# A change to a kernel

A Trainium2 kernel in raw Bass. Each change is traced through the code before it is run; then its result is given, and at the end why.

## The inputs

From the reference program:

~~~python
D_MODEL = 1024
BATCH = 1
SEQ = 256
DEPTH = 1
GRID_W = 64
CTX_LEN = 256
HEAD_DIM = 64
N_Q_HEADS = 8
N_KV_HEADS = 2
Q_PER_KV = N_Q_HEADS // N_KV_HEADS
ATTN_WIDTH = N_Q_HEADS * HEAD_DIM
KV_WIDTH = N_KV_HEADS * HEAD_DIM
WINDOW = 128
BLOCK = 128
ROPE_BASE = 10000.0
ROPE_PAIRS = HEAD_DIM // 4
CONV_WIDTH = D_MODEL // 2
CONV_K = 3
PEER_HEADS = 8
PEER_KEY_DIM = 256
PEER_N_KEYS = 128
PEER_N_EXPERTS = PEER_N_KEYS * PEER_N_KEYS
PEER_TOPK = 16
PEER_CHUNK = 128
N_MOD = 6
EPS = 1e-6
NEG_INF = -1e30
PROJ_SIZES = (ATTN_WIDTH, KV_WIDTH, KV_WIDTH, CONV_WIDTH, CONV_WIDTH, CONV_WIDTH, D_MODEL, D_MODEL)
PROJ_WIDTH = sum(PROJ_SIZES)
PROJ_SPLITS = tuple(int(s) for s in np.cumsum(PROJ_SIZES)[:-1])
KV_START = ATTN_WIDTH
KV_END = ATTN_WIDTH + 2 * KV_WIDTH
DEPTH_2 = 2
N_HEADS = 16
N_KV_HEADS_2 = 4
ROT_DIM = HEAD_DIM // 4
ROPE_THETA = 500000.0
MOBA_BLOCK = 256
MOBA_TOPK = 3
MOBA_QCHUNK = 32
D_FF = 2816
CONV_W = 3
N_A = DEPTH_2 // 2
N_B = DEPTH_2 - N_A
def setup_inputs(seed=0):
    out = dict(first_inputs(seed))
    for name, value in second_inputs(seed + 1).items():
        if name != "x":
            out[name + "_2"] = value
    return out
def setup_inputs(seed=0):
    import zlib
    import numpy as np
    out = dict(_drawn_inputs(seed))
    spreads = {}
    factors = {'attn_sink': 8.0,
     'attn_norm_2': 8.0,
     'kv_norm_2': 8.0,
     'sinks_b_2': 61.225,
     'ffn_norm_2': 4.712,
     'conv_b_2': 8.0,
     'final_norm_2': 8.316}
    for name, (base, spread) in spreads.items():
        noise = np.random.default_rng([zlib.crc32(name.encode()), seed]).standard_normal(out[name].shape)
        drawn = base * np.exp(spread * noise) if base else spread * noise
        out[name] = jnp.asarray(drawn.astype(out[name].dtype))
    for name, factor in factors.items():
        out[name] = (out[name] * factor).astype(out[name].dtype)
    return out
~~~

## The kernel

This version passes the check below. Parts that the changes do not touch are left out, as marked.

~~~python
from contextlib import ExitStack
import numpy as np
import concourse.bass as bass
from concourse import mybir
F32 = mybir.dt.float32
F32R = mybir.dt.float32r
U32 = mybir.dt.uint32
I32 = mybir.dt.int32
ALU = mybir.AluOpType
ACT = mybir.ActivationFunctionType
AX = mybir.AxisListType
P = 128
# ... lines 13 to 16 left out
HD = 64
# ... lines 18 to 23 left out
W_IN_CHUNKS = [2, 0, 1] + list(range(3, 17))
# ... lines 25 to 83 left out
def shape_constants():
    c = np.zeros((P, C_END), np.float32)
    c[:, C_IDENT:C_IDENT + P] = np.eye(P)
    for m in range(P):
        d, base = m % HD, m - m % HD
        quarter, half = HD // 4, HD // 2
        first = (d % half) < quarter
# ... lines 91 to 100 left out
        where = (t // 64 if d < half else t % 64).astype(np.float32)
# ... lines 102 to 118 left out
        self.before = 0
# ... lines 120 to 133 left out
def build(nc, a, out):
    ctx = ExitStack()
    with ctx:
# ... lines 137 to 157 left out
        (wlow,) = over(("wlow", [P, SLOTS, CHUNK], F32R))
        wring = sb("wring", [P, SLOTS, CHUNK])
# ... lines 160 to 203 left out
        banks = ctx.enter_context(nc.psum_tensor("banks", [P, 8, 512], F32))
# ... lines 205 to 248 left out
        scaled, h_ready = sem("scaled"), sem("h_ready")
        kv_made, kv_read = sem("kv_made"), sem("kv_read")
        proj_made, proj_read = sem("proj_made"), sem("proj_read")
        rot_made, roped = sem("rot_made"), sem("roped")
        dup_made, dup_read = sem("dup_made"), sem("dup_read")
        w_rounded, w_split = sem("w_rounded"), sem("w_split")
# ... lines 255 to 294 left out
        def attention_plan(which):
            heads, each = ((HEADS_1, 2), (HEADS_2, 4), (HEADS_2, 4))[which]
            plan = dict(groups=[], which=which)
            for half in range(heads // 8):
                for qb in range(TB):
                    for first in range(8 * half, 8 * half + 8, each):
                        blocks = 4 if which == 0 else qb + 1
                        heads_in = list(range(first, first + each, 2)) + list(range(first + 1, first + each, 2))
                        g = dict(n=group_count[0], first=first, heads=heads_in, qb=qb, blocks=blocks,
                                 half=half, last=first + each == 8 * half + 8)
# ... lines 305 to 307 left out
                        g["sink0"] = (8 * half, None, 8 + 8 * half)[which]
                        plan["groups"].append(g)
# ... lines 310 to 312 left out
                plan.update(q=q2, k=lambda h: k2[:, h // 2, :], v=v2, vcol=lambda h: h * HD, o=o2)
            else:
                plan.update(q=q2, k=lambda h: kdup2[:, h // 4, :], v=v2, vcol=lambda h: (h // 4) * HD, o=o2)
            groups = plan["groups"]
            for i in range(len(groups) + 4):
                if 1 <= i <= len(groups):
                    g = groups[i - 1]
                    g["quads"] = []
                    for _ in range(len(g["heads"]) * g["blocks"] // 4):
                        g["quads"].append((quad_count[0], quad_count[1]))
                        quad_count[0] += 1
                        quad_count[1] += 1
                if 3 <= i < len(groups) + 3 and groups[i - 3]["last"]:
                    g = groups[i - 3]
                    g["finish"], g["finish_quad"] = finish_count[0], quad_count[0]
                    finish_count[0] += 1
                    quad_count[0] += 1
            plan["quads_end"] = quad_count[0]
            return plan
        plans = [attention_plan(n) for n in range(3)]
        every_group = [g for plan in plans for g in plan["groups"]]
        for g in every_group:
            done = [f["finish"] for f in every_group if f["last"] and f["n"] < g["n"] and f["bank"] == g["bank"]]
            g["finish_before"] = done[-1] if done else None
        finish_quads = [g["finish_quad"] for g in every_group if g["last"]]
        def sinks_before(g):
            return sum(f["last"] and f["sink0"] is not None for f in every_group[:g["n"]])
        def exps_before(g):
            return sum(len(f["heads"]) for f in every_group[:g["n"]])
        def norm_bank(norm):
            return banks[:, (4, 5, 4, 6, 5, 6, 6, 6)[norm], 0:T]
        def normed(norm, tiles=KT):
            return norm * KT // 2 + (tiles + 1) // 2
        proj2 = [[("q", n) for n in range(4)] + [("k", n) for n in range(4)] + [("v", n) for n in range(4)],
                 [("k", 0)] + [("q", n) for n in range(4)] + [("v", 0)]]
        def chunk_of(w, n):
            return w[n * P:(n + 1) * P, :]
        chunks = []
        fills = [0] * SLOTS
        splits = 0
        def add(src, used, kts=KT, split=True):
            nonlocal splits
            slot = len_of_ring[0] % SLOTS
            len_of_ring[0] += 1
            c = dict(src=src, used=used, slot=slot, kts=kts, landed=16 * (fills[slot] + 1))
            fills[slot] += 1
            if split:
                c["split"] = splits
                splits += 1
            chunks.append(c)
            return c
        len_of_ring = [0]
        mod_chunks, in_chunks = [], []
        def add_mods(first, last):
            for p in range(first, last):
                mod_chunks.append(add(chunk_of(a["w_mod"], MODS_PE[p]), (mod_rows, p + 1), split=False))
        def mod_bank(p):
            if p >= ROWS_2:
# ... lines 371 to 377 stand in the diff
        mix_chunks = [add(chunk_of(a["w_mix_out"], i), (mix_made, 9 + i)) for i in range(4)]
        pq_chunks = [add(chunk_of(a["peer_w_q"], i), (pq_made, i + 1), split=False) for i in range(8)]
        add_mods(ROWS_2, ROWS_3)
        proj2_chunks, wo_chunks, ffn_plan = [], [], []
        for l in range(LAYERS):
            if l == 0:
                srcs = [chunk_of(a["w_qkv_a_2"], i) for i in range(12)]
            else:
                srcs = ([chunk_of(a["w_kv_b_2"], 0)] + [chunk_of(a["w_q_b_2"], i) for i in range(4)] +
                        [chunk_of(a["w_kv_b_2"], 1)])
            done = sum(len(c) for c in proj2_chunks)
            proj2_chunks.append([add(src, (proj2_made, done + i + 1)) for i, src in enumerate(srcs)])
            wo_chunks.append([add(chunk_of((a["w_o_a_2"], a["w_o_b_2"])[l], i), (wo_made, 4 * l + i + 1))
                              for i in range(4)])
            first = splits
            up0 = l * 2 * FF_STEPS
            gate = add(chunk_of(a["w_up_2"], up0), (gate_made, l * FF_STEPS + 1))
            value = add(chunk_of(a["w_up_2"], up0 + FF_STEPS), (value_made, l * FF_STEPS + 1))
            slots = [gate["slot"], value["slot"], len_of_ring[0] % SLOTS]
            ffn_plan.append(dict(slots=slots, fills=[fills[slots[0]] - 1, fills[slots[1]] - 1, fills[slots[2]]],
                                 split=first))
            len_of_ring[0] += 2
            fills[slots[0]] += FF_STEPS
            fills[slots[1]] += FF_STEPS - 1
            fills[slots[2]] += FF_STEPS - 1
            splits += 3 * FF_STEPS - 2
        to_split = [c for c in chunks if "split" in c]
        def half_views(slot, kts, tensor):
            v = tensor[:, slot, :].rearrange("p (k n) -> p k n", k=kts)
            if kts == 2:
                return [v[:, j, :] for j in range(2)]
            n = CHUNK // kts // 2
            return [v[:, :, j * n:(j + 1) * n] for j in range(2)]
        def ffn_split(l, kind, i, last=False):
            base = 2 * ffn_plan[l]["split"]
            if kind == "down":
                return base + 4 + 6 * i + (0 if last else 4)
            return base + (0 if kind == "gate" else 2) + (6 * i - 2 if not isinstance(i, int) or i > 0 else 0)
        block = ctx.enter_context(nc.Block())
        @block.sync
        def _(sp):
            held = [None] * SLOTS
            def load(slot, src, used):
                if held[slot] is not None:
                    sp.wait_ge(*held[slot])
                sp.dma_start(wring[:, slot, :], src).then_inc(landed[slot], 16)
                held[slot] = used
            def load_mod(i):
                sp.dma_start(mod_early[i].rearrange("p k n -> p (k n)"), chunk_of(a["w_mod"], i)).then_inc(mod_in[i], 16)
            for i in range(3):
                load_mod(i)
            sp.dma_start(xT[:, :, :].rearrange("p k t -> p (k t)"), a["x"]).then_inc(x_in, 16)
            for i in range(3, MODS_EARLY):
                load_mod(i)
            sp.dma_start(cT[:, :, :].rearrange("p k t -> p (k t)"), a["ctx"]).then_inc(ctx_in, 16)
            at = 0
            while at < SLOTS:
# ... lines 435 to 437 left out
            for l in range(LAYERS + 1):
                while at < len(chunks):
                    c = chunks[at]
                    if c is in_chunks[5]:
                        sp.wait_ge(h_ready, normed(1))
# ... lines 443 to 474 left out
        def _(pe):
            high_low = ((a_high, a_low), (c_high, c_low), (f_high, f_low))
            def passes(dst, w, x, k, first, last, w_moves=False):
                (wh, wl), (xh, xl) = w, x
                for n, (l, r) in enumerate(((wh, xh), (wh, xl), (wl, xh))):
                    if w_moves:
                        l, r = r, l
                    mm = nc.tensor.matmul(dst, l(k), r(k), start=first and n == 0, stop=last and n == 2)
                return mm
            def tile_pair(bank, c, operand, coming=None, only=(0, 1), columns=0):
                for j in only:
                    if columns % 2 == 0:
                        half = j if c["kts"] == KT else columns // 2
                        if j == 0 or c["kts"] == KT:
                            pe.wait_ge(w_split, 2 * c["split"] + half + 1)
                    at = (columns + j) * P
                    wh, wl = (t[:, c["slot"], :].rearrange("p (k n) -> p k n", k=c["kts"])[:, :, at:at + P]
                              for t in (whigh, wlow))
                    for k in range(c["kts"]):
                        if coming is not None and j == only[0] and k % 2 == 0:
                            pe.wait_ge(coming[0], coming[1] + k // 2 + 1)
                        mm = passes(banks[:, bank, j * T:(j + 1) * T],
                                    (lambda k: wh[:, k, :], lambda k: wl[:, k, :]),
                                    (lambda k: operand[0][:, k, :], lambda k: operand[1][:, k, :]),
                                    k, k == 0, k == c["kts"] - 1)
                return mm
# ... lines 501 to 509 left out
            def token_major(dst, c, operand, tb, lo, width):
                for k in range(KT):
                    mm = passes(dst, tuple((lambda k, t=t: t[:, c["slot"], :].rearrange("p (k n) -> p k n", k=KT)
# ... lines 513 to 521 left out
                    if k % 2 == 0:
                        pe.wait_ge(norm_squares, (norms * KT + k) // 2 + 1)
                    mm = nc.tensor.matmul(norm_bank(norms), averaging, src[:, k, :], start=(k == 0),
                                          stop=(k == KT - 1))
                mm.then_inc(norm_sums, 1)
                norms += 1
            def scale_columns(which):
                pe.wait_ge(scale_ready, which + 1)
                for b in range(TB):
                    mm = nc.tensor.matmul(banks[:, 7, b:b + 1], rstd[0:1, 0, b * P:(b + 1) * P], ones[0:1, 0:1],
                                          start=True, stop=True)
                mm.then_inc(rcol_made, 1)
            def mod_turn(p):
                pe.wait_ge(mod_row_read, p + 1)
                for j in range(2):
                    t = 2 * MODS_PE[p] + j
                    mm = nc.tensor.transpose(banks[:, 7, 2 * t:2 * t + 2], mod_row[:, p % 2, j * P:(j + 1) * P],
                                             ident[0:2, 0:2])
                mm.then_inc(mod_made, 1)
            def mod_chunk(p):
                started = p not in (0, ROWS_1, ROWS_2)
                if started and mod_bank(p) == mod_bank(p - 1):
                    mod_turn(p - 1)
                if p < ROWS_1:
                    pe.wait_ge(mod_in[MODS_PE[p]], 16)
                    w = mod_early[MODS_PE[p]]
                else:
                    c = mod_chunks[p - ROWS_1]
                    pe.wait_ge(landed[c["slot"]], c["landed"])
                    w = wring[:, c["slot"], :].rearrange("p (k n) -> p k n", k=KT)
                for k in range(KT):
                    mm = nc.tensor.matmul(banks[0:2, mod_bank(p), WIDE:2 * WIDE], csil[:, k, :], w[:, k, :],
                                          start=(k == 0), stop=(k == KT - 1))
                mm.then_inc(mod_rows, 1)
                if started and mod_bank(p) != mod_bank(p - 1):
                    mod_turn(p - 1)
                if p + 1 in (ROWS_1, ROWS_2, ROWS_3):
                    mod_turn(p)
            def mod_columns(n):
                pe.wait_ge(mod_added, n + 1)
                for j in range(2):
                    t = 2 * MODS_DVE[n] + j
                    for which in range(2):
                        mm = nc.tensor.matmul(banks[:, 7, 2 * t + which:2 * t + which + 1],
                                              mod_sum[:, n, which, j * P:(j + 1) * P], ones[:, 0:1], start=True,
                                              stop=True)
                mm.then_inc(mod_columns_made, 1)
            pe.wait_ge(cond_ready, 1)
            for p in range(ROWS_1):
                mod_chunk(p)
                if p == 1:
                    norm_sum()
                if p == 3:
                    mod_columns(0)
            mod_columns(1)
            pe.wait_ge(norm_squares, KT)
            norm_sum(ctx_squares)
            def key_value(j, half):
                c = in_chunks[0]
                wh, wl = (t[:, c["slot"], :].rearrange("p (k n) -> p k n", k=KT)[:, :, half * P:(half + 1) * P]
                          for t in (whigh, wlow))
                pe.wait_ge(w_split, half + 1)
                for k in range(KT):
                    if k % 2 == 0 and half == 0:
                        pe.wait_ge(h_ready, normed(j, k + 2))
                    mm = passes(banks[:, 3 + 3 * half, j * T:(j + 1) * T], (lambda k: wh[:, k, :], lambda k: wl[:, k, :]),
                                (lambda k: high_low[j][0][:, k, :], lambda k: high_low[j][1][:, k, :]), k, k == 0,
                                k == KT - 1)
                if j == 1:
                    mm.then_inc(kv_made, 1)
            key_value(0, 0)
            key_value(0, 1)
            for i in range(16):
                if i == 1:
                    key_value(1, 0)
                    key_value(1, 1)
                if i >= 3:
                    pe.wait_ge(proj_read, i - 2)
                mm = tile_pair(i % 3, in_chunks[i + 1], high_low[0])
                mm.then_inc(proj_made, 1)
                if i == 3:
                    pe.wait_ge(kv_read, 2)
                    nc.tensor.matmul(banks[:, 3, 0:T], const[:, C_ROT1:C_ROT1 + P], kraw[:, 0:T], start=True,
                                     stop=True).then_inc(rot_made, 1)
                    pe.wait_ge(proj_read, 2)
                    for g in range(2):
                        nc.tensor.matmul(banks[:, 5 + g, :], const[:, C_ROT1:C_ROT1 + P],
                                         q1[:, 2 * g:2 * g + 2, :].rearrange("p k t -> p (k t)"), start=True,
                                         stop=True).then_inc(rot_made, 1)
                if i == 6:
                    pe.wait_ge(roped, 1)
                    for g in range(2):
                        nc.tensor.matmul(banks[:, 3 + g, :], const[:, C_DUP + g * P:C_DUP + (g + 1) * P], kraw,
                                         start=True, stop=True).then_inc(dup_made, 1)
                if i == 8:
                    pe.wait_ge(roped, 2)
                    for b4 in range(4):
                        mm = nc.tensor.transpose(banks[:, 5, b4 * P:(b4 + 1) * P], kv_turned[:, b4 * P:(b4 + 1) * P], ident)
                    mm.then_inc(kv_made, 1)
            def attention(which):
                plan = plans[which]
                groups = plan["groups"]
                def score(g):
                    pair = g["n"] % 2
                    if g["n"] >= 2:
                        pe.wait_ge(score_read, g["n"] - 1)
                    width = g["blocks"] * P
                    each = len(g["heads"]) // 2
                    for j, h in enumerate(g["heads"]):
                        base = (h % 2) * HD
                        at = (j % each) * width
                        mm = nc.tensor.matmul(banks[:, 2 * pair + j // each, at:at + width],
                                              plan["q"][base:base + HD, h // 2, g["qb"] * P:(g["qb"] + 1) * P],
                                              plan["k"](h)[base:base + HD, 0:width], start=True, stop=True)
                    mm.then_inc(score_made, 1)
                def bank_of(quad):
                    if quad >= 2:
                        pe.wait_ge(quad_copied, quad - 1)
                    return 4 + quad % 2
                def turn(g):
                    for n, (quad, _e) in enumerate(g["quads"]):
                        bank = bank_of(quad)
                        for b in range(4):
                            at = 4 * n + b
                            if at % g["blocks"] == 0:
                                pe.wait_ge(exp_ready, exps_before(g) + at // g["blocks"] + 1)
                            mm = nc.tensor.transpose(banks[:, bank, b * P:(b + 1) * P],
                                                     scores[:, g["n"] % 2, at * P:(at + 1) * P], ident)
                        mm.then_inc(quad_turned, 1)
                def weigh(g):
                    blocks = g["blocks"]
                    if g["first"] % 8 == 0 and g["finish_before"] is not None:
                        pe.wait_ge(o_scaled, g["finish_before"] + 1)
                    for n, (quad, e) in enumerate(g["quads"]):
                        pe.wait_ge(quad_copied, quad + 1)
                        for b in range(4):
                            at = 4 * n + b
                            h = g["heads"][at // blocks]
                            kb = at % blocks
# ... lines 661 to 672 left out
                def wo_part(g, half):
                    if half == 0 and g < 3:
                        pe.wait_ge(score_read, groups[len(groups) - 2 + g // 2]["n"] + 1)
                    c = wo_chunks[which - 1][g]
                    for j in range(2):
                        pe.wait_ge(w_split, 2 * c["split"] + j + 1)
                        for k in range(4 * half, 4 * half + 4):
                            for n, (w, x) in enumerate(((whigh, a_high), (whigh, a_low), (wlow, a_high))):
                                mm = nc.tensor.matmul(
                                    banks[:, g, j * T:(j + 1) * T],
                                    w[:, c["slot"], :].rearrange("p (k n) -> p k n", k=KT)[:, k, j * P:(j + 1) * P],
                                    x[:, k, :], start=(half == 0 and j == 0 and k == 0 and n == 0),
# ... lines 685 to 707 left out
            pe.wait_ge(proj_read, 16)
# ... lines 709 to 713 left out
            for n, c in enumerate(out_chunks):
# ... lines 715 to 718 left out
                for j in range(2):
                    if g >= 4:
                        pe.wait_ge(mix_read, g - 3)
                    mm = tile_pair(g % 4, c, high_low[n // 2], columns=2 * j)
# ... lines 723 to 725 left out
            for i, c in enumerate(mix_chunks):
                mm = tile_pair(g % 4, c, high_low[0], (merge_ready, 0) if i == 0 else None)
# ... lines 728 to 731 left out
            def key_scores(h):
# ... lines 733 to 735 left out
                for b in range(TB):
                    for half in range(2):
                        at = (2 * b + half) * P
                        mm = nc.tensor.matmul(banks[:, 4 + h % 2, at:at + P],
                                              peer_q[:, h % 2, half, b * P:(b + 1) * P], keysT[:, 2 * h + half, :],
# ... lines 741 to 776 left out
            for n in range(ROWS):
                b, k = divmod(n, CHOSEN)
                pe.wait_ge(diag_ready, n + 1)
                for half in range(2):
                    mm = nc.tensor.matmul(banks[:, 2 + 2 * b + half, :], diag[:, n % DIAGS, :],
                                          ring[n % RING][:, D + half * 512:D + (half + 1) * 512],
# ... lines 783 to 798 left out
            for l in range(LAYERS):
# ... lines 800 to 811 left out
                for (kind, c), chunk in zip(proj2[l], proj2_chunks[l]):
# ... lines 813 to 817 left out
                    operand = high_low[2 if l == 1 and kind != "q" else 0]
                    if m >= 3:
                        pe.wait_ge(proj2_read, m - 2)
                    if kind == "v":
                        pe.wait_ge(w_split, 2 * chunk["split"] + 2)
# ... lines 823 to 826 left out
                    else:
                        mm = tile_pair(m % 3, chunk, operand, (h_ready, normed(norm, 0)) if norm else None)
# ... lines 829 to 834 left out
                    if kind != "v":
                        pending.append(m)
# ... lines 837 to 850 left out
                def ffn_up(i, first=False):
                    for s, made, taken in ((0, gate_made, gate_taken), (1, value_made, value_taken)):
                        if not (first and l == 0):
                            pe.wait_ge(taken, i + f0)
                        for j in range(2):
                            pe.wait_ge(w_split, ffn_split(l, ("gate", "value")[s], i) + (j + 1))
                            wh, wl = (t[:, slots[s], :].rearrange("p (k n) -> p k n", k=KT)[:, :, j * P:(j + 1) * P]
                                      for t in (whigh, wlow))
                            for k in range(KT):
                                if first and s == 0 and j == 0 and k % 2 == 0:
                                    pe.wait_ge(h_ready, normed((3, 6)[l], k + 2))
# ... lines 862 to 868 left out
                def ffn_down(i, first=False, last=False):
                    pe.wait_ge(ff_ready, i + (f0 + 1))
                    for kk in range(2):
                        pe.wait_ge(w_split, ffn_split(l, "down", i, last) + (kk + 1))
# ... lines 873 to 875 left out
                        for t in range(KT):
                            for n, (w, g) in enumerate(((wh, gh), (wh, gl), (wl, gh))):
# ... lines 878 to 906 left out
        def _(act):
# ... lines 908 to 912 left out
            def copy(dst, src):
                return nc.scalar.activation(dst, src, ACT.Copy)
            def flat(v):
                return v.rearrange("p k t -> p (k t)")
            def round_weights(slot, kts, landed_value):
# ... lines 918 to 920 left out
                for src, dst in zip(half_views(slot, kts, wring), half_views(slot, kts, whigh)):
                    copy(dst, src).then_inc(w_rounded, 1)
# ... lines 923 to 928 left out
            def square(src, ready, count, step=1, dst=hT):
# ... lines 930 to 932 left out
                for g in range(4):
                    act.wait_ge(ready, count + (g + 1) * step)
                    nc.scalar.activation(dst[:, 2 * g:2 * g + 2, :], src[:, 2 * g:2 * g + 2, :],
                                         ACT.Square).then_inc(norm_squares, 1)
                norms += 1
            def sqrt(norm):
                act.wait_ge(norm_sums, norm + 1)
                nc.scalar.activation(root[:, norm % 2, :], norm_bank(norm), ACT.Sqrt,
                                     bias=const[:, C_EPS:C_EPS + 1]).then_inc(norm_root, 1)
            def square_x(norm):
                square(xT, x_part, 0)
                sqrt(norm)
            def round_gained(part, gain, high):
                for g in range(4):
                    act.wait_ge(x_part, part + g + 1)
                    for k in (2 * g, 2 * g + 1):
                        ins = nc.scalar.activation(high[:, k, :], xT[:, k, :], ACT.Copy, scale=gain[:, k:k + 1])
                    ins.then_inc(h_rounded, 1)
            def columns_out(which):
                act.wait_ge(rcol_made, which + 1)
                copy(rcol, banks[:, 7, 0:TB]).then_inc(rcol_read, 1)
            def rows_out(i):
                act.wait_ge(mod_rows, i + 1)
                if i >= 2:
                    act.wait_ge(mod_made, i - 1)
                copy(mod_row[:, i % 2, :], banks[0:2, mod_bank(i), WIDE:2 * WIDE]).then_inc(mod_row_read, 1)
            act.wait_ge(vec_in, 16)
            nc.scalar.activation(csil[:, :, :].rearrange("p k s -> p s k"),
                                 vcol[:, V_C:V_C + 16].rearrange("p (s k) -> p s k", s=2), ACT.Silu).then_inc(cond_ready, 1)
            for p in range(ROWS_1):
                if p == 1:
                    square(xT, x_in, 16, step=0)
                if p == 2:
                    act.wait_ge(ident_in, 16)
                    sqrt(0)
                if p == 5:
                    act.wait_ge(mod_rows, 1)
                    square(cT, ctx_in, 16, step=0, dst=ctx_squares)
                rows_out(p)
            round_next()
            def shift(dst, count, group, which, high=None):
                for k in range(KT):
                    act.wait_ge(scaled, count + k + 1)
                    ins = nc.scalar.activation(dst[:, k, :], dst[:, k, :], ACT.Identity,
                                               bias=mod[:, group * KT + k, which:which + 1])
                    ins.then_inc(shifted_x if high is not None else shifted, 1)
                    if high is not None and k % 2:
                        act.wait_ge(shifted_x, count + k + 1)
                        copy(high[:, k - 1:k + 1, :], dst[:, k - 1:k + 1, :]).then_inc(h_rounded, 1)
            def round_norm(count, src, high):
                for g in range(4):
                    act.wait_ge(scaled, count + 2 * g + 2)
                    copy(high[:, 2 * g:2 * g + 2, :], src[:, 2 * g:2 * g + 2, :]).then_inc(h_rounded, 1)
            shift(hT, 0, 0, 0, a_high)
            round_next()
            sqrt(1)
            shift(cT, KT, 0, 1, c_high)
            round_next()
            dests = [(q1, 0, ACT.Copy), (q1, 1, ACT.Copy)]
            for d in (gb, gc, gu):
                dests += [(d, 0, ACT.Copy), (d, 1, ACT.Copy)]
# ... lines 994 to 1006 stand in the diff
                        copy(kdup1[:, g, :], banks[:, 3 + g, :]).then_inc(dup_read, 1)
                if i == 9:
                    act.wait_ge(kv_made, 3)
                    copy(v1.rearrange("p b n -> p (b n)"), banks[:, 5, :]).then_inc(kv_read, 1)
                    act.wait_ge(angles_ready, 1)
                    nc.scalar.activation(sin2[:, :], tmp[:, 0, 0:T], ACT.Sin)
                    nc.scalar.activation(cos2[:, :], tmp[:, 0, T:2 * T], ACT.Sin).then_inc(tables_ready, 1)
                if i < 14:
                    round_next()
                if i == 10:
                    act.wait_ge(z_made, 1)
                    copy(flat(c_high[:, 0:4, :]), flat(zconv[:, :, :])).then_inc(z_rounded, 1)
            def attention(which):
                plan = plans[which]
                groups = plan["groups"]
                def exps(g):
                    width = g["blocks"] * P
                    act.wait_ge(max_ready, g["n"] + 1)
                    for j, h in enumerate(g["heads"]):
                        part = scores[:, g["n"] % 2, j * width:(j + 1) * width]
                        nc.scalar.activation(part, part, ACT.Exp, bias=lowered[:, g["half"], g["qb"], h % 8:h % 8 + 1],
                                             accum_out=expsum[:, g["half"], g["qb"], h % 8:h % 8 + 1]
                                             ).then_inc(exp_ready, 1)
                    if g["last"] and g["sink0"] is not None:
                        act.wait_ge(sink_shifted, sinks_before(g) + 1)
                        nc.scalar.activation(sinkexp[:, g["half"], g["qb"], :], sinkexp[:, g["half"], g["qb"], :],
                                             ACT.Exp).then_inc(sink_ready, 1)
                def copies(g):
                    for quad, e in g["quads"]:
                        act.wait_ge(quad_turned, quad + 1)
                        if e >= 4:
                            act.wait_ge(pv_made, e - 3)
                        copy(probsT[:, e % 4, :], banks[:, 4 + quad % 2, :]).then_inc(quad_copied, 1)
                def heads_out(g):
                    act.wait_ge(quad_turned, g["finish_quad"] + 1)
                    part = (slice(None), slice(4 * g["half"], 4 * g["half"] + 4), slice(g["qb"] * P, (g["qb"] + 1) * P))
                    copy(plan["o"][part], banks[:, 4 + g["finish_quad"] % 2, :].rearrange("p (t q) -> p t q", t=4)
                         ).then_inc(quad_copied, 1)
                    act.wait_ge(quad_copied, g["finish_quad"] + 1)
                    copy(a_high[part], plan["o"][part]).then_inc(o_rounded, 1)
                for i in range(len(groups) + 4):
                    if i < len(groups):
                        exps(groups[i])
                    if 1 <= i <= len(groups):
                        copies(groups[i - 1])
                    if which == 0:
                        rows_out(ROWS_1 + i)
                    if which > 0 and i == 1:
                        round_next()
                    if 3 <= i < len(groups) + 3 and groups[i - 3]["last"]:
                        heads_out(groups[i - 3])
            attention(0)
            for _ in range(3):
                round_next()
            for g in range(4):
                if g < 2:
                    round_next()
# ... lines 1064 to 1107 left out
            def acc_out(b):
                act.wait_ge(row_used, (b + 1) * CHOSEN)
                for half in range(2):
                    copy(peer_acc[:, b, half * 512:(half + 1) * 512], banks[:, 2 + 2 * b + half, :]
# ... lines 1112 to 1131 left out
            for l in range(LAYERS):
# ... lines 1133 to 1155 left out
                for n, (kind, c) in enumerate(proj2[l]):
# ... lines 1157 to 1174 left out
                if l == 1:
                    act.wait_ge(dup2_made, 4)
                    copy(flat(kdup2[:, :, :]), banks[:, 6:8, :].rearrange("p b n -> p (b n)")).then_inc(dup2_read, 1)
# ... lines 1178 to 1241 left out
        def _(dve):
            step = Steps(dve, dve_step)
            def flat(v):
                return v.rearrange("p k t -> p (k t)")
            V = nc.vector
            def angles():
# ... lines 1248 to 1254 left out
                step.link(V.tensor_scalar(turns, turns, 12582912.0, None, ALU.add))
                step.link(V.tensor_scalar(turns, turns, -12582912.0, None, ALU.add))
                for part in (6.28125, 1.9340515136718750e-3, 1.2556659146e-6):
                    step.link(V.scalar_tensor_tensor(out=ang, in0=turns, scalar=-part, in1=ang, op0=ALU.mult, op1=ALU.add))
# ... lines 1259 to 1261 left out
                V.tensor_scalar(tmp[:, 0, T:2 * T], turns, -1.0, float(np.pi / 2), ALU.mult, ALU.add).then_inc(angles_ready, 1)
            split_next = iter(to_split)
            def low_weights(slot, kts, count):
                for j, (w, high, low) in enumerate(zip(*(half_views(slot, kts, t) for t in (wring, whigh, wlow)))):
                    dve.wait_ge(w_rounded, count + (j + 1))
                    V.tensor_tensor(low, w, high.bitcast(F32), ALU.subtract).then_inc(w_split, 1)
            def low_next():
                c = next(split_next, None)
                if c is not None:
                    low_weights(c["slot"], c["kts"], 2 * c["split"])
            def low_pair(dst, src, high):
                return V.tensor_tensor(dst, src, high.bitcast(F32), ALU.subtract)
# ... lines 1274 to 1276 left out
            def scale(dst, src, i, gain, ready, pairs=None, norm=None):
                def low(g):
                    dve.wait_ge(h_rounded, normed(norm, 2 * g + 2))
                    sl = slice(2 * g, 2 * g + 2)
                    low_pair(pairs[1][:, sl, :], dst[:, sl, :], pairs[0][:, sl, :]).then_inc(h_ready, 1)
                for k in range(KT):
                    V.scalar_tensor_tensor(out=dst[:, k, :], in0=src[:, k, :], scalar=gain[:, k:k + 1],
# ... lines 1284 to 1288 left out
            def low_gained(norm, gain, high, low):
                for g in range(4):
# ... lines 1291 to 1294 left out
                    ins.then_inc(h_ready, 1)
            def modulation(first, last):
                bias = vcol[:, V_BMOD + first:V_BMOD + last].unsqueeze(2).to_broadcast([P, last - first, 2])
                return V.tensor_tensor(mod[:, first:last, :],
                                       banks[:, 7, 2 * first:2 * last].rearrange("p (t s) -> p t s", s=2), bias, ALU.add)
            def gains(n, group, which, norm):
                return V.scalar_tensor_tensor(out=gain1[:, n, :], in0=mod[:, group * KT:(group + 1) * KT, which],
                                              scalar=1.0, in1=vcol[:, norm:norm + KT], op0=ALU.add, op1=ALU.mult)
            def mod_by_rows(n):
                w = mod_early[MODS_DVE[n]]
                dve.wait_ge(mod_in[MODS_DVE[n]], 16)
                for k in range(KT):
                    step.settle()
                    for which in range(2):
# ... lines 1309 to 1311 left out
                        else:
                            ins = V.scalar_tensor_tensor(out=total, in0=w[:, k, :], scalar=csil[:, k, which:which + 1],
                                                         in1=total, op0=ALU.mult, op1=ALU.add)
# ... lines 1315 to 1346 left out
            V.tensor_tensor(kraw[:, 0:T], kraw[:, 0:T], tmp[:, 0, 0:T], ALU.add).then_inc(roped, 1)
            for g in range(2):
# ... lines 1349 to 1355 left out
                V.tensor_tensor(pair, pair, t, ALU.add).then_inc(roped, 1)
# ... lines 1357 to 1362 left out
            dve.wait_ge(proj_read, 8)
            step.link(V.tensor_tensor(flat(gu[:, :, :]), flat(gu[:, :, :]), flat(gc[:, :, :]), ALU.mult))
# ... lines 1365 to 1370 left out
            for k in range(CONV_TILES):
                step.mark(V.scalar_tensor_tensor(out=zconv[:, k, 1:T], in0=gu[:, k, 0:T - 1], scalar=tap(0, k),
                                                 in1=zconv[:, k, 1:T], op0=ALU.mult, op1=ALU.add))
            step.settle()
            for k in range(CONV_TILES):
                step.mark(V.scalar_tensor_tensor(out=zconv[:, k, 0:T - 1], in0=gu[:, k, 1:T], scalar=tap(2, k),
                                                 in1=zconv[:, k, 0:T - 1], op0=ALU.mult, op1=ALU.add))
            step.settle()
            V.tensor_tensor(flat(zconv[:, :, :]), flat(zconv[:, :, :]), flat(gb[:, :, :]), ALU.mult).then_inc(z_made, 1)
# ... lines 1380 to 1382 left out
            low_pair(flat(c_low[:, 0:4, :]), flat(zconv[:, :, :]), flat(c_high[:, 0:4, :])).then_inc(z_ready, 1)
# ... lines 1384 to 1386 left out
            def attention(which):
                groups = plans[which]["groups"]
                def maxima(g):
# ... lines 1390 to 1397 left out
                    for r in range(2):
                        ins = V.scalar_tensor_tensor(
                            out=part[:, r], in0=banks[:, 2 * (n % 2) + r, 0:heads // 2 * width].rearrange(
                                "p (h w) -> p h w", w=width), scalar=SCALE,
                            in1=g["mask"].unsqueeze(1).to_broadcast([P, heads // 2, width]), op0=ALU.mult, op1=ALU.add)
# ... lines 1403 to 1406 left out
                    low = by_parity(lowered[:, g["half"], g["qb"], lo:lo + heads])
# ... lines 1408 to 1413 left out
                    if g["last"] and g["sink0"] is not None:
                        dve.wait_ge(max_ready, n + 1)
                        V.tensor_tensor(sinkexp[:, g["half"], g["qb"], :], lowered[:, g["half"], g["qb"], :],
                                        sinks[:, g["sink0"]:g["sink0"] + 8], ALU.subtract).then_inc(sink_shifted, 1)
                def normalise(g):
                    half, qb = g["half"], g["qb"]
                    dve.wait_ge(exp_ready, exps_before(g) + len(g["heads"]))
                    total = expsum[:, half, qb, :]
                    if g["sink0"] is not None:
                        dve.wait_ge(sink_ready, sinks_before(g) + 1)
                        step.link(V.tensor_tensor(total, total, sinkexp[:, half, qb, :], ALU.add))
# ... lines 1425 to 1431 left out
                def low_out(g):
                    part = (slice(None), slice(4 * g["half"], 4 * g["half"] + 4), slice(g["qb"] * P, (g["qb"] + 1) * P))
# ... lines 1434 to 1451 left out
            for g in range(8):
                dve.wait_ge(mix_made, g + 1)
                sl = slice(2 * (g % 4), 2 * (g % 4) + 2)
                if g < 4:
                    V.tensor_tensor(flat(merged[:, sl, :]), banks[:, g, :], flat(sg_a[:, sl, :]),
# ... lines 1457 to 1459 left out
                else:
                    V.tensor_tensor(tmp[:, g % 2, :], banks[:, g % 4, :], flat(sg_c[:, sl, :]),
                                    ALU.mult).then_inc(mix_read, 1)
                    dve.wait_ge(mix_read, g + 1)
                    V.tensor_tensor(flat(merged[:, sl, :]), flat(merged[:, sl, :]), tmp[:, g % 2, :],
                                    ALU.add).then_inc(merge_made, 1)
                    if g > 4:
                        for j in (g - 5, g - 4)[:1 + (g == 7)]:
                            pair = slice(2 * j, 2 * j + 2)
                            dve.wait_ge(merge_rounded, j + 1)
                            low_pair(flat(a_low[:, pair, :]), flat(merged[:, pair, :]),
                                     flat(a_high[:, pair, :])).then_inc(merge_ready, 1)
                    if g in (6, 7):
                        low_next()
            for g in range(4):
                dve.wait_ge(mix_made, 9 + g)
                for j in range(2):
                    k = 2 * g + j
                    ins = V.scalar_tensor_tensor(out=xT[:, k, :], in0=banks[:, g, j * T:(j + 1) * T],
                                                 scalar=mod[:, 2 * KT + k, 0:1], in1=xT[:, k, :], op0=ALU.mult,
                                                 op1=ALU.add)
# ... lines 1481 to 1514 left out
            def pair_sums(j):
                step.mark(V.tensor_tensor(cand[:, 0:8 * TOPK].rearrange("p (i j) -> p i j", i=8),
                                          top_v[:, 0, 0:8].unsqueeze(2).to_broadcast(three),
                                          top_v[:, 1, :].unsqueeze(1).to_broadcast(three), ALU.add))
                step.mark(V.tensor_tensor(cand[:, 8 * TOPK:PAIRS], top_v[:, 0, 8:16],
                                          top_v[:, 1, 0:1].to_broadcast([P, 8]), ALU.add))
# ... lines 1521 to 1536 left out
            def true_ranks(j):
                step.settle()
                step.mark(V.tensor_tensor(part_f[:, 0, :], part_f[:, 0, :], beyond[:, :], ALU.add))
# ... lines 1540 to 1548 left out
            def key_numbers(j):
                step.settle()
                step.mark(V.tensor_reduce(ids_f[:, :, :], hits[:, :, :, :], AX.X, ALU.add))
            def expert_numbers(j):
                step.settle()
                step.mark(V.scalar_tensor_tensor(out=ids_f[:, 0, :], in0=ids_f[:, 0, :], scalar=float(N_KEYS),
                                                 in1=ids_f[:, 1, :], op0=ALU.mult, op1=ALU.add))
# ... lines 1556 to 1576 left out
            def normalise_shares(g):
                dve.wait_ge(best_exp, g + 1)
                part = shares[:, g * TOPK:(g + 1) * TOPK]
                step.link(V.tensor_reduce(gsum[:, 0, g:g + 1], part, AX.X, ALU.add))
                step.link(V.reciprocal(gsum[:, 1, g:g + 1], gsum[:, 0, g:g + 1]))
                V.tensor_scalar(part, part, gsum[:, 1, g:g + 1], None, ALU.mult).then_inc(share_ready, 1)
            def dot_product(n):
                b, k = divmod(n, CHOSEN)
                dve.wait_ge(row_in[n % RING], 16 * (n // RING + 1))
                V.tensor_tensor_reduce(out=ring[n % RING][:, 0:D], in0=ring[n % RING][:, 0:D], in1=h2tok[:, b, :],
                                       scale=1.0, scalar=0.0, op0=ALU.mult, op1=ALU.add,
                                       accum_out=dots[:, b, k:k + 1]).then_inc(dot_ready, 1)
            def turned_in(b):
                for g in range(2):
                    dve.wait_ge(acc_turned, 2 * b + g + 1)
                    for j in range(4):
                        k = 4 * g + j
                        part = xT[:, k, b * P:(b + 1) * P]
                        ins = V.scalar_tensor_tensor(out=part, in0=banks[:, g, j * P:(j + 1) * P],
                                                     scalar=mod[:, 5 * KT + k, 0:1], in1=part, op0=ALU.mult,
                                                     op1=ALU.add)
# ... lines 1598 to 1651 left out
            for l in range(LAYERS):
# ... lines 1653 to 1662 left out
                for n, (kind, c) in enumerate(proj2[l]):
                    if kind != "v":
                        dst = (q2 if kind == "q" else k2)[:, 2 * c:2 * c + 2, :]
# ... lines 1666 to 1668 left out
                        step.mark(V.tensor_tensor(dst, src, cosb2, ALU.mult))
# ... lines 1670 to 1672 left out
                        V.tensor_tensor(dst, dst, t, ALU.add).then_inc(roped2, 1)
# ... lines 1674 to 1681 left out
                for g in range(4):
                    dve.wait_ge(wo_made, 4 * l + g + 1)
                    ins = V.tensor_tensor(flat(xT[:, 2 * g:2 * g + 2, :]), banks[:, g, :],
                                          flat(xT[:, 2 * g:2 * g + 2, :]), ALU.add)
# ... lines 1686 to 1698 left out
                def taps(i, s, count):
                    begun, done = ((gate_begun, gate_done), (value_begun, value_done))[s]
                    dve.wait_ge(begun, i + (f0 + 1))
                    for back in (1, 2):
                        tap0 = V_CONVW + (l * CONV_W + 2 - back) * 2 * FF_TILES + s * FF_TILES
                        for j in range(2):
                            ins = V.scalar_tensor_tensor(
                                out=cbuf[:, s, j, back:T], in0=ubuf[:, s, j, 0:T - back],
                                scalar=vcol[:, bass.ds(i * 2 + (tap0 + j), 1)], in1=cbuf[:, s, j, back:T],
                                op0=ALU.mult, op1=ALU.add)
# ... lines 1709 to 1738 left out
                for g in range(4):
                    ins = V.tensor_tensor(flat(xT[:, 2 * g:2 * g + 2, :]), banks[:, g, :],
                                          flat(xT[:, 2 * g:2 * g + 2, :]), ALU.add)
# ... lines 1742 to 1749 left out
def vectors(v):
# ... lines 1751 to 1754 left out
    for part, end in zip(order, [8, V_BMOD, V_N1, V_N2, V_FINAL1, V_CONV1, V_KVN, V_FINAL2, V_FINAL2 + KT, V_ATTN, V_FFN,
                                 V_CONVB, V_CONVB + LAYERS * 2 * FF_TILES, V_CONVW, V_END]):
        rows.append(np.zeros((end - at, P), np.float32) if part is None else part.reshape(end - at, P))
# ... lines 1758 to 1762 left out
NAMES = ["w_mod", "w_in", "w_attn_out", "w_conv_out", "w_mix_out", "peer_w_q", "w_qkv_a_2", "w_o_a_2", "w_kv_b_2",
         "w_q_b_2", "w_o_b_2", "w_up_2", "w_down_2"]
COLUMN_CHUNKS = {"w_mod": WIDE, "w_in": WIDE, "w_attn_out": 512, "w_conv_out": 512, "w_mix_out": WIDE, "peer_w_q": WIDE,
# ... lines 1766 to 1795 left out
~~~

## The check

Each version is built for the chip and then run in the instruction-level simulator with its race detector on. The run must end, and the outputs must be finite and agree with the reference within bounds. A version can fail by a data race, a semaphore race, a deadlock, NaN or inf, wrong values, a read of memory that it has not written, or a refusal by the build. The simulator fills memory that was never written with NaN and refuses most reads of bytes that still belong to an earlier tile. The race detector takes semaphore waits and drains, with what follows from them, as order. Queue order serves between TensorE's matmuls and transposes, except in the row-tile case below; on another engine it does not order a compute instruction's write after an earlier compute instruction's read, whatever the distance. It also counts as data races, when nothing orders them, two engines on one PSUM bank and 32-partition quadrant, reads included; two matmuls from different row tiles of one tiling mode into one bank and quadrant; and two Pool instructions in which different Q7 cores both read or both write the same 16 partitions, the cores being counted from each operand's start partition. A wait on an engine's compute instruction covers its earlier compute instructions. Most reads of SBUF or PSUM bytes last written under another tensor's name are refused, padding included.

## Change 1, to the kernel above

~~~diff
--- before.py
+++ after.py
@@ -371,7 +371,7 @@
                 return 6
             return 7 if ROWS_1 <= p else p % 2
         for i, c in enumerate(W_IN_CHUNKS):
-            in_chunks.append(add(chunk_of(a["w_in"], c), (proj_made, i) if i else (kv_made, 2)))
+            in_chunks.append(add(chunk_of(a["w_in"], c), (proj_made, i) if i else (w_split, 2)))
         add_mods(ROWS_1, ROWS_2)
         out_chunks = [add(chunk_of(w, i), (mix_made, 4 * b + 2 * i + 2), kts=4)
                       for b, w in enumerate((a["w_attn_out"], a["w_conv_out"])) for i in range(2)]
@@ -994,13 +994,13 @@
             for d in (sg_a, sg_c):
                 dests += [(d, j, ACT.Sigmoid) for j in range(4)]
             for i, (dst, j, func) in enumerate(dests):
-                if i == 1:
+                act.wait_ge(proj_made, i + 1)
+                nc.scalar.activation(flat(dst[:, 2 * j:2 * j + 2, :]), banks[:, i % 3, :], func).then_inc(proj_read, 1)
+                if i == 0:
                     act.wait_ge(kv_made, 1)
                     copy(kraw, banks[:, 3, :]).then_inc(kv_read, 1)
                     act.wait_ge(kv_made, 2)
                     copy(kv_turned, banks[:, 6, :]).then_inc(kv_read, 1)
-                act.wait_ge(proj_made, i + 1)
-                nc.scalar.activation(flat(dst[:, 2 * j:2 * j + 2, :]), banks[:, i % 3, :], func).then_inc(proj_read, 1)
                 if i == 7:
                     for g in range(2):
                         act.wait_ge(dup_made, g + 1)
~~~

### Trace

1. Hunks in order.
   - Hunk 1: the guard stored for `in_chunks[0]` becomes `(w_split, 2)` instead of `(kv_made, 2)`. It touches the SP load into `wring` slot 0, and through it the `whigh`/`wlow` slot 0 that PE reads.
   - Hunk 2: on ACT, the copies out of banks 3 and 6 into `kraw` and `kv_turned`, with their `kv_made` waits, move from the head of trip i=1 to trip i=0, after the bank 0 read and before that trip's `round_next()`. It touches `kv_made`, `kv_read`, `proj_made`, `proj_read`, `kraw`, `kv_turned`.

2. Does `w_split` 2 mean chunk 0? The `in_chunks` loop makes the first printed `add` calls, with split numbers 0 to 16 and slots i % SLOTS. `low_weights` gives two increments per chunk, in DVE order, so value 2 is the second half of chunk 0.

3. Is `wring` slot 0 free at that point? Its readers are the ACT `copy(dst, src).then_inc(w_rounded, 1)` and the DVE subtract. DVE waits `w_rounded` for each half before its `w_split` increment. SP's wait on 2 therefore follows both readers of both halves. PE reads `whigh` and `wlow` in `key_value`, never `wring`. The DMA overwrite is ordered.

4. Does anything still keep `whigh` slot 0 until `key_value(1, 1)` ends? The old SP guard did so through landing; now the rounding of chunk SLOTS can find its data landed early. ACT's `round_next()` calls are one after the mod rows (chunk 0), one after `shift(hT…)` (chunk 1), one after `shift(cT…)` (chunk 2), then one per trip i < 14, giving chunk i+3. The FFN plan takes three distinct slots, `gate`, `value` and the next, so SLOTS is at least 3. The value itself is in a left-out line.

5. Worst case SLOTS=3: chunk 3 goes into slot 0 and is rounded in trip 0. In the new order trip 0 first runs `act.wait_ge(kv_made, 1)` and `act.wait_ge(kv_made, 2)`. The second increment is on the last matmul of `key_value(1, 1)`, and a wait on it covers PE's earlier reads. With the old placement the round would have preceded those waits; the move closes that. For SLOTS=4 or 5 the reuse falls in trip 1 or 2, later still.

6. `wlow` slot 0: DVE writes it for the reused slot only after `w_rounded`, which ACT raises after the `kv_made` wait. PE's `wl` reads are thus finished. DVE's own read of old `whigh` precedes `w_split` 2, then SP, then `landed`, then the ACT write, so that direction is ordered too.

7. Can the moved waits deadlock? ACT trip 0 needs `proj_made` 1, which is PE i=0 on chunk 1, rounded before the loop. Then PE i=1 runs `key_value(1, …)`, needing `w_split` 2 and `h_ready` up to normed(1)=8. Those need `h_rounded` from `shift(cT…)`, also before the loop. PE waits for `proj_read` only from i=3. No printed edge there needs chunk 3. DVE's order between `scale` and `low_next` is in left-out lines. ACT rounds chunk 2 only after all context tiles are scaled, so a chunk 3 split ahead of the context lows would be odd, but cannot be excluded from print.

8. Trip by trip: i=0 reads bank 0, then copies banks 3 and 6, then rounds chunk 3. i=1 waits `proj_made` 2 and reads bank 1, then rounds chunk 4. PE at i=2 needs chunk 3 split, which now follows `kv_made` 2, already raised at PE i=1. No cycle. Last trip i=15 is untouched.

9. Banks: ACT reads bank 3 after `kv_made` 1 while PE writes 6, 1 or 2. PE's write of bank 3 at i=3 waits `kv_read` 2. Bank 0 is rewritten at i=3 after `proj_read` 1. The order of `q1`, `kraw` and `kv_turned` writes on ACT is the same as before; only the round moved behind them.

10. Semaphore order of `landed`: the second increment in slot 0 follows ACT's wait for 16 through `w_rounded` and `w_split`. Later SP loads keep their own guards: chunk SLOTS+1 waits `proj_made` 1, covering its slot's PE reads. Left-out SP loads near `in_chunks[5]` keep their `h_ready` wait.

11. Weighing: the riskiest access is the ACT write of `whigh` slot 0 for the refilled chunk, closed by `act.wait_ge(kv_made, 2)` ahead of trip 0's `round_next()`. The residual doubt is the unseen DVE order. The forecast is a pass.

Verdict before the run: it passes the check (chance of passing: 88 in 100).

### Result

The version failed with a data race.

~~~text
RaceCondition: Single-core race (core 0)
READ(wlow) without proper synchronization with prior op WRITE(wring) that updates landed0 to 32, but this READ only waited on landed0 >= 16. The prior op is SDMA packets on HWDGE queue of SP (qSPDynamicHW) engines 0,1,2,3,4,5,6,7,8,9,10,11,12,13,14,15 (#14 on engine 0).
Prior Instruction I-67 :  SP DMACopy wait:S[w_split]>=2 out=[dt.float32@wring_set:[[6144, 128], [1, 2048]]] in=[dt.float32@in_w_in_set+786432:[[2048, 128], [1, 2048]]] queue=qSPDynamicHW mode=Copy oob_is_err=True cce_op=AluOpType.bypass single_packet=False ant_dge_precooked=True  update:S[landed0]+=16
Current Instruction I-431 :  PE Matmult out=[dt.float32@banks_set+1536:[[4096, 128], [1, 256]]] in=[dt.float32r@a_high_set:[[2048, 128], [1, 256]], dt.float32r@wlow_set:[[6144, 128], [1, 128]]] start_tensor_calc=False stop_tensor_calc=False tile_size=(128, 128) tile_position=(0, 0) 
~~~

## Why change 1 failed

Another version passed the same check. Against the failing version (the hunks that bear on the fault; 3 others are left out):

~~~diff
--- before.py
+++ after.py
@@ -370,8 +370,10 @@
             if p >= ROWS_2:
                 return 6
             return 7 if ROWS_1 <= p else p % 2
-        for i, c in enumerate(W_IN_CHUNKS):
-            in_chunks.append(add(chunk_of(a["w_in"], c), (proj_made, i) if i else (w_split, 2)))
+        in_order = [1, 0] + list(range(2, len(W_IN_CHUNKS)))
+        for i in in_order:
+            in_chunks.append(add(chunk_of(a["w_in"], W_IN_CHUNKS[i]), (proj_made, i) if i else (kv_made, 2)))
+        in_chunks[0:2] = in_chunks[1], in_chunks[0]
         add_mods(ROWS_1, ROWS_2)
         out_chunks = [add(chunk_of(w, i), (mix_made, 4 * b + 2 * i + 2), kts=4)
                       for b, w in enumerate((a["w_attn_out"], a["w_conv_out"])) for i in range(2)]
~~~

`wlow` and `wring` share bytes. The message pairs READ(wlow) with WRITE(wring), and the code declares `(wlow,) = over(("wlow", [P, SLOTS, CHUNK], F32R))` directly before `wring` in the same shape. So `V.tensor_tensor(low, w, high.bitcast(F32), ALU.subtract)` turns a ring slot into its low part in place (likely; `over` itself is not printed), and PE's `wl` operand lives in the ring.

Rows step 6144 and a chunk is 2048, so SLOTS is 3. Chunk 3 (offset 786432 = 3·128·2048) refills slot 0. Its guard `(w_split, 2)` passes when DVE has just written that low part, before `key_value` is known to have read it. I-431 writes offset 1536 = 3·512, bank 3, with `a_high`: `key_value(0, 0)`. Its order reaches back only to `landed0 >= 16`, while I-67 raises it to 32.

The earlier guard `(kv_made, 2)` waited for the last matmul of `key_value(1, 1)`. Hunk 1 of the repair restores it, now for whichever slot holds that chunk: a cure. The rule, that a slot must not be reloaded before its last reader, comes from the code and the message.

A chip could be harmed: engines and DMA are unsynchronised, so matmuls could take chunk 3's raw weights as low parts (not run).

The trace in hindsight. Step 3 went wrong: "PE reads `whigh` and `wlow` in `key_value`, never `wring`. The DMA overwrite is ordered." It assumed that three names mean three buffers. The printed `over(("wlow", …))` beside `wring` of equal shape asked which bytes `wlow` lies over. The other guards gave a second sign: `(proj_made, i)`, `(mix_made, 9 + i)` and `(proj2_made, done + i + 1)` all wait for PE even on split chunks. Step 4 explained such a wait by `whigh` alone, which it protects through landing, and did not ask whether PE also reads the ring's bytes. Step 10 even noted that such guards cover "its slot's PE reads", without asking why.

Step 6 is incomplete for the same reason: its sentences on DVE's write hold, but it names no other later writer of `wlow` slot 0, and the SP load writes those bytes first, without waiting for `kv_made`. Step 5's closure therefore holds for `whigh` only, and step 11 ranked the wrong access as riskiest. SLOTS=3, step 5's worst case, is the real value.

To carry over. When a DMA refill guard is moved to an earlier semaphore, list the readers of the slot's bytes under every tensor name laid over them, not just the readers of the name the DMA writes. If sibling guards all wait for one engine, find what that engine reads there before dropping the wait.
